# A change to a kernel

A Trainium2 kernel in raw Bass. Each change is traced through the code before it is run; then its result is given, and at the end why.

## The inputs

From the reference program:

~~~python
D_MODEL = 1024
BATCH = 1
SEQ = 1024
DEPTH = 2
N_META = 16
CONV_CH = 512
CONV_K = 31
ATT_HEADS = 8
HEAD_DIM = 64
ATT_WIDTH = ATT_HEADS * HEAD_DIM
IDX_HEADS = 8
IDX_DIM = 64
TOPK_MAX = 256
Q_BLOCK = 128
ROPE_THETA = 10000.0
AB_SPLIT_WIDTHS = (CONV_CH, CONV_CH, ATT_WIDTH, ATT_WIDTH, ATT_WIDTH, IDX_HEADS * IDX_DIM, IDX_DIM, IDX_HEADS)
RNN_WIDTH = 1280
RNN_BLOCKS = 10
RNN_BLOCK_W = RNN_WIDTH // RNN_BLOCKS
RNN_CONV_K = 4
RG_C = 8.0
N_GROUPS = 4
EXPERTS_PER_GROUP = 8
N_EXPERTS = N_GROUPS * EXPERTS_PER_GROUP
TOP_K_INNER = 2
D_EXPERT = 512
EXPERT_BLOCK = 128
LN_EPS = 1e-5
DN_ALPHA = (2 * DEPTH) ** 0.25
DN_BETA = (8 * DEPTH) ** -0.25
N_EVEN = (DEPTH + 1) // 2
N_ODD = DEPTH // 2
kernel_name = 'hybrid_conv_dsa_rglru_hmoe'
~~~

The reference program's inputs, by name, type and shape:

~~~text
x: float32 [1, 1024, 1024]
meta_tokens: float32 [16, 1024]
ab_w_in: float32 [1, 1024, 3144]
ab_conv_w: float32 [1, 31, 512]
ab_conv_b: float32 [1, 512]
ab_ln_g: float32 [1, 512]
ab_ln_b: float32 [1, 512]
ab_w_out: float32 [1, 1024, 1024]
c_w_in: float32 [1, 1024, 2560]
c_conv_w: float32 [1, 4, 1280]
c_conv_b: float32 [1, 1280]
c_gate_a_w: float32 [1, 10, 128, 128]
c_gate_a_b: float32 [1, 1280]
c_gate_x_w: float32 [1, 10, 128, 128]
c_gate_x_b: float32 [1, 1280]
c_lambda: float32 [1, 1280]
c_w_out: float32 [1, 1280, 1024]
moe_router_group_w: float32 [2, 1024, 4]
moe_router_group_b: float32 [2, 4]
moe_router_expert_w: float32 [2, 1024, 32]
moe_router_expert_b: float32 [2, 32]
moe_w_gate: float32 [2, 32, 1024, 512]
moe_w_up: float32 [2, 32, 1024, 512]
moe_w_down: float32 [2, 32, 512, 1024]
ln_mix_g: float32 [2, 1024]
ln_mix_b: float32 [2, 1024]
ln_ffn_g: float32 [2, 1024]
ln_ffn_b: float32 [2, 1024]
~~~

## The kernel

This version passes the check below. Parts that the changes do not touch are left out, as marked.

~~~python
from contextlib import ExitStack
import numpy as np
import concourse.bass as bass
from concourse import mybir
ALU = mybir.AluOpType
ACT = mybir.ActivationFunctionType
F32 = mybir.dt.float32
F32R = mybir.dt.float32r
BF16 = mybir.dt.bfloat16
I32 = mybir.dt.int32
U32 = mybir.dt.uint32
X = mybir.AxisListType.X
P = 128
# ... lines 14 to 16 left out
SEQ = 1024
T = META + SEQ
# ... lines 19 to 22 left out
CT = CONV_CH // P
# ... lines 24 to 28 left out
NG, EPG, NE = 4, 8, 32
# ... lines 30 to 32 left out
UNIT = P // 2
MAXU = (2 * T + NE * (UNIT - 1)) // UNIT
MAXC = -(-MAXU // 2)
# ... lines 36 to 48 left out
PH = 8
NPH = T // PH
SHIFTS = -(-(CONV_K + PH - 1) // PH)
CG = CONV_CH * PH // P
# ... lines 53 to 57 left out
C_ROW = C_IB + MAXC
# ... lines 59 to 63 left out
UNUSED = 4096
# ... lines 65 to 78 left out
    def __init__(self, eng, sem, base=0):
        self.eng, self.sem, self.base, self.n = eng, sem, base, 0
    def link(self, ins):
        self.n += 1
        ins.then_inc(self.sem, 1)
        self.eng.wait_ge(self.sem, self.base + self.n)
# ... lines 85 to 101 left out
    def sb(self, name, shape, dtype=F32, side=None):
        return self.stack.enter_context(self.nc.sbuf_tensor(name, shape, dtype, side=side))
    def ps(self, name, shape):
        return self.stack.enter_context(self.nc.psum_tensor(name, shape, F32))
    def sem(self, name):
        self.sems.append(self.nc.alloc_semaphore(name))
        return self.sems[-1]
# ... lines 109 to 112 left out
def project_pairs(nc, name, hT_hi, hT_lo, w_d, pair0, loops, act_step, step, last_step, steps, store, extra,
                  weights, beside, beside_act, prefetch, behind_act, behind_pool):
    with Ctx(nc) as c:
# ... lines 116 to 124 left out
        used, stored, finished = (c.sem(name + n) for n in ("_used", "_stored", "_finished"))
# ... lines 126 to 129 left out
        def _(sp):
            def load(p):
                for s in range(2):
                    sp.wait_ge(lo_done[s], p)
                    sp.dma_start(raw[:, s, :], w_d[bass.ds(p + pair0, 1), :, s, :].rearrange("a p n -> (a p) n")
                                 ).then_inc(w_loaded[s], 16)
            def store_pair(p):
                sp.wait_ge(used, p + 2)
                store(sp, tmp, p, stored)
            for s in range(2):
                sp.sem_inc(w_loaded[s], 16)
            sp.sem_inc(stored, STORE_INC)
# ... lines 142 to 151 left out
            sp.wait_ge(stored, STORE_INC * (n_stored + 1))
        @block.scalar
        def _(act):
# ... lines 155 to 162 left out
            for s in range(2):
                act.sem_inc(taken[s], 1)
                act.sem_inc(hi_done[s], 1)
            beside_act(act, 0)
            for kind, (a, b) in enumerate(loops):
# ... lines 168 to 176 left out
        def lows_and_steps(eng):
# ... lines 178 to 181 left out
            def work(kind, p, steps0):
# ... lines 183 to 187 left out
                if kind == 0:
                    eng.wait_ge(stored, p * STORE_INC + STORE_INC)
# ... lines 190 to 192 left out
            eng.sem_inc(used, 1)
            for s in range(2):
                eng.sem_inc(lo_done[s], 1)
            base = 0
            split_lo(1, 0)
            for kind, (a, b) in enumerate(loops):
# ... lines 199 to 229 left out
    first, last = min(-(-a // PH) * PH, b), b // PH * PH
    return [(i, j) for i, j in ((a, first), (first, last), (last, b)) if j > i]
def rotary_pairs(nc, name, hT_hi, hT_lo, w_pairs_d, pair0, loops, cs, rot_d, rot0, glu=None, **kw):
    def extra(c):
        return {"u": c.sb(name + "_u", [P, 2, TP]), "ro": c.sb(name + "_ro", [P, 2, TP])}
    def store(eng, t, r, stored):
        for h4 in range(4):
            eng.dma_start(rot_d[bass.ds(r + rot0, 1), h4, :, :, :].rearrange("a h p n -> (a p) h n"),
                          t["ro"][32 * h4:32 * h4 + 32, :, :]).then_inc(stored, 16)
# ... lines 239 to 254 left out
    def last_step(eng, gates, ps, p):
        tile = glu_tile(glu, p - loops[0][1])
        for j in range(3):
            for a, b in phase_runs(j * TC, min((j + 1) * TC, T)):
                r, n = a % PH, a // PH
                rows = min(PH, b - a)
                by_phase = lambda x: x.rearrange("p (n r) -> p r n", r=rows)
                last = eng.tensor_tensor(tile[:, r:r + rows, n:n + (b - a) // rows], by_phase(gates[:, a:b]),
# ... lines 263 to 281 left out
def index_and_gates(nc, hT_d, hT_hi, hT_lo, w_d, cs, cos_d, sin_d, small, const, logits, rot_d, stage, score, qi, glu, weights, relu_out):
# ... lines 283 to 290 left out
    with Ctx(nc) as c:
# ... lines 292 to 300 left out
        h_hi_done, h_lo_done, w_hi_done, w_lo_done, tile_mm, taken, turned, stored, cs_loaded, small_loaded, zeroed, chain = (
            c.sem("qki_" + n) for n in ("h_hi", "h_lo", "w_hi", "w_lo", "mm", "taken", "turned", "stored", "cs", "small", "zeroed", "chain"))
# ... lines 303 to 313 left out
        def _(sp):
# ... lines 315 to 325 left out
            def store(i):
                sp.wait_ge(turned, i + 1)
                for h4 in range(4):
                    sp.dma_start(rot_d[ROT_QI + ORDER_P[i], h4, :, :, :].rearrange("h p n -> p h n"), ro[32 * h4:32 * h4 + 32, :, :]
                                 ).then_inc(stored, 16)
# ... lines 331 to 349 left out
            sp.wait_ge(stored, STORE_INC)
# ... lines 351 to 354 left out
            sp.wait_ge(stored, 2 * STORE_INC)
# ... lines 356 to 360 left out
            sp.wait_ge(stored, 3 * STORE_INC)
# ... lines 362 to 442 left out
        def _(dve):
# ... lines 444 to 451 left out
            def rotate(i):
                cos, sin = cs[:, 0, :], cs[:, 1, :]
                dve.wait_ge(taken, 2 * i + 2)
                if i:
                    dve.wait_ge(stored, STORE_INC * i)
# ... lines 457 to 506 left out
            for n, (b, h0, heads) in enumerate(SCORE_UNITS):
# ... lines 508 to 608 left out
class Keys:
    STEPS = 3
    BEFORE = 2
    def __init__(self, c):
        self.thr, self.cand, self.cnt, self.need = (c.sb(n, [P, 8], U32) for n in ("thr", "cand", "cnt", "need"))
    def in_psum(self, c):
        ps = c.ps("key_ps", [P, 512])
        self.most, self.keep, self.bit = ps[:, 0:8], ps[:, 8:16].bitcast(U32), ps[:, 16:24].bitcast(U32)
    def search(self, dve, step, counted, act_counted, score, junk):
        thr, cand, keep, bit = self.thr[:, 0:NPICK], self.cand[:, 0:NPICK], self.keep[:, 0:NPICK], self.bit[:, 0:1]
        cnt = lambda a, b: self.cnt[:, a:b].bitcast(F32)
        ours = [(n, b) for n, b in enumerate(PICKED) if b not in ON_ACT]
        ch = Chain(dve, step)
        for n, b in enumerate(PICKED):
# ... lines 623 to 626 left out
        for i in range(KEY_BITS):
# ... lines 628 to 631 left out
            for k, (n, b) in enumerate(ours):
# ... lines 633 to 805 left out
    at, norm_at, k = [None] * N, [], 0
# ... lines 807 to 820 left out
UNIT_OF = {n: u for u, ns in enumerate(UNITS) for n in ns}
# ... lines 822 to 825 left out
GROUP_IN = {n: g for g, n in enumerate(GROUP_ROUNDS, FIRST_GROUPS)}
# ... lines 827 to 831 left out
def first_loads(pre, rot_d, band_d, band_loaded, loaded):
    b_raw = pre[:, 0:BAND_RING * SHIFTS * P].rearrange("p (s n) -> p s n", s=BAND_RING)
    raw = pre[:, RAW_AT:].rearrange("p (s n) -> p s n", s=2)
    def load_head(sp, h):
        for j, row in enumerate((ROT_Q, ROT_K)):
# ... lines 837 to 841 left out
def attention_and_conv(nc, first, band_loaded, loaded, const, v, score, oT, glu4, cb, lnp, a_d, aT, ahead, w_out_d):
    at, norm_at = group_order()
    turned_before = [sum(len(key_groups(b)) for _, b in STEPS[:n]) for n in range(N + 1)]
    with Ctx(nc) as d:
# ... lines 846 to 855 left out
        mean, half = d.sb("conv_mean", [P, NPH]), d.sb("conv_half", [P, 2 * CG])
# ... lines 857 to 869 left out
        stored = [d.sem(f"conv_stored{t}") for t in range(CT)]
# ... lines 871 to 887 left out
        def groups(n, early):
            part = slice(0, EARLY_GROUPS) if early else slice(EARLY_GROUPS, None)
            return list(enumerate(key_groups(STEPS[n][1]), at[n]))[part]
# ... lines 891 to 894 left out
        def _(sp):
# ... lines 896 to 912 left out
            def store_tile(t):
                sp.wait_ge(swished, t + 1)
                for r in range(PH):
                    sp.dma_start(a_d[P * t:P * (t + 1), :, :].rearrange("(g c) r n -> c g r n", c=GC)[:, :, r, :],
                                 glu4[GC * r:GC * (r + 1), W4 * t:W4 * (t + 1), PAD:]).then_inc(stored[t], 16)
            def load_tile(t):
                sp.wait_ge(stored[t], 16 * PH)
# ... lines 920 to 928 left out
        def _(pool):
            def split(h, part):
                s, j = h % 2, part // 2
                hi, lo, rows = ((qs, qs, slice(64, P)), (k_hi, k_lo, slice(0, P)))[j]
# ... lines 933 to 938 left out
                else:
                    pool.wait_ge(hi_done, 2 * (h - 1) + j + 1)
                    pool.tensor_tensor(lo[rows, s, :], raw[rows, j, :], hi[rows, s, :].bitcast(F32), ALU.subtract
                                       ).then_inc(lo_done, 1)
                    pool.wait_ge(lo_done, 2 * h + j + 1)
            def line(g):
                pool.wait_ge(turned_on, g + 1)
                pool.tensor_scalar(group(g), group(g), half[:, g:g + 1], half[:, CG + g:CG + g + 1], ALU.mult, ALU.add
                                   ).then_inc(lined, 1)
            pool.tensor_scalar(half[:], lnp[:], 0.5, None, ALU.mult).then_inc(halved, 1)
# ... lines 949 to 1050 left out
        def _(act):
# ... lines 1052 to 1054 left out
            def beside(n):
# ... lines 1056 to 1070 left out
                if 0 <= t < CT:
# ... lines 1072 to 1075 left out
                    for i in range(W4):
                        g = W4 * t + i
                        act.activation(spare[:, t % 2, i, :], group(g), ACT.Tanh, bias=half[:, CG + g:CG + g + 1],
                                       scale=half[:, g:g + 1]).then_inc(turned_on, 1)
# ... lines 1080 to 1087 left out
            def p_high(n, early):
# ... lines 1089 to 1091 left out
                for k, js in groups(n, early):
                    act.wait_ge(t_mm, k + 1)
                    rows = key_rows(n)
                    src = t_ps[k % 2][0:rows, 0:len(js) * P].rearrange("p (j q) -> p j q", q=P)[:, :, 0:q]
                    act.activation(pT[0:rows, n % 2, js[0]:js[-1] + 1, 0, 0:q], src, ACT.Copy).then_inc(p_hi_done, 1)
# ... lines 1097 to 1126 left out
        def _(dve):
# ... lines 1128 to 1135 left out
            def p_low(n, early):
# ... lines 1137 to 1139 left out
                for k, js in groups(n, early):
                    dve.wait_ge(p_hi_done, turned_before[n] + k - at[n] + 1)
                    rows = key_rows(n)
                    src = t_ps[k % 2][0:rows, 0:len(js) * P].rearrange("p (j q) -> p j q", q=P)[:, :, 0:q]
                    two = pT[0:rows, n % 2, js[0]:js[-1] + 1, :, 0:q]
# ... lines 1145 to 1219 left out
def layer_norm_rows(dve, ch, x, add_rows, between, stat, gb, q, out, out_free, var_done, root_done, normed, n):
    for j, a in enumerate(HALVES):
# ... lines 1222 to 1236 left out
class Picks:
    def __init__(self, c):
        self.oh = c.sb("pick_o", [P, 2, NB, NE], side=RIGHT)
        self.both, self.run = (c.sb("pick_" + n, [P, NB, NE], BF16, side=RIGHT) for n in ("both", "run"))
# ... lines 1241 to 1244 left out
    def work(self, c, name):
        self.g8, self.e8 = c.sb(name + "_pg8", [P, 8]), c.sb(name + "_pe8", [P, 8])
        self.g_at, self.e_at = c.sb(name + "_pga", [P, 8], U32), c.sb(name + "_pea", [P, 8], U32)
# ... lines 1248 to 1272 left out
        last = pe.matmul(out, self.tri[:, 0, :], self.both[:, b, :], start=True, stop=b == first)
# ... lines 1274 to 1277 left out
        sel, at, at_i = work
# ... lines 1279 to 1309 left out
def mix_out(nc, name, const, srcs, w_d, resid_d, gb_d, wr_d, rb_d, h_d, sum_d, logits, picks, first, ahead, first_parts, scratch=None):
# ... lines 1311 to 1317 left out
    def first_piece(i):
        at = next(at for at, (_, _, ks, _) in enumerate(src_tiles) if starts[i] < ks.stop)
# ... lines 1320 to 1329 left out
    with Ctx(nc) as c:
        S, H, A = ahead.split, len(ahead.homes), len(ahead.raw)
# ... lines 1332 to 1345 left out
        place_work = (c.sb(name + "_sel", [P, 2, NB, NE]), c.sb(name + "_at", [P, 2, NB]), c.sb(name + "_ati", [P, 2, NB], I32))
        var_done, root_done = c.sem(name + "_vd"), c.sem(name + "_rtd")
        p_loaded = c.sem(name + "_pl")
        r_loaded, stored = ([c.sem(name + f"_{what}{s}") for s in range(2)] for what in ("rl", "sd"))
# ... lines 1350 to 1357 left out
        def _(sp):
# ... lines 1359 to 1366 left out
            for n, b in enumerate(blocks):
# ... lines 1368 to 1371 left out
        def _(pool):
            for n, b in enumerate(blocks):
                pool.wait_ge(normed, 2 * n + 2)
                for dst in (h_d, sum_d):
                    pool.dma_start(dst[tok0(b) - row0:tok0(b) - row0 + toks(b), :], h2[n % 2][0:toks(b), :]).then_inc(stored[n % 2], 16)
            for s in range(2):
                pool.wait_ge(stored[s], 32 * len(blocks[s::2]))
        @block.scalar
        def _(act):
# ... lines 1381 to 1399 left out
            for n, b in enumerate(blocks):
# ... lines 1401 to 1411 left out
        def _(dve):
# ... lines 1413 to 1441 left out
            for n, b in enumerate(blocks):
# ... lines 1443 to 1454 left out
                def out_free():
                    if n >= 2:
                        dve.wait_ge(stored[n % 2], 32 * (n // 2))
# ... lines 1458 to 1461 left out
                dve.sem_inc(res_used, 1)
# ... lines 1463 to 1470 left out
        def _(pe):
            def product(n, beside=None):
# ... lines 1473 to 1478 left out
                for i, (k, j) in enumerate(order):
# ... lines 1480 to 1499 left out
            def router(n):
                q = toks(blocks[n])
                if n:
                    pe.wait_ge(l_done, n)
                for k in range(KC):
                    if k % 4 == 0:
                        pe.wait_ge(t_taken, 2 * n + k // 4 + 1)
                    last = pe.matmul(l_ps[0:q, 0:NL], hT[:, k, 0:q], wr[:, k, :], start=(k == 0), stop=(k == KC - 1))
                last.then_inc(l_mm, 1)
            def rank(n):
                pe.wait_ge(chosen, n + 1)
                if n:
                    pe.wait_ge(rank_read, n)
                picks.count(pe, rank_ps[:, 0:NE], blocks[n], first).then_inc(rank_mm, 1)
            product(0)
            pe.wait_ge(p_loaded, 64)
            for n in range(N - 1):
                last = n == N - 2
                def beside(i):
                    if i == TURN_AT:
                        if n:
                            rank(n - 1)
                        if not last:
                            turn(n)
                product(n + 1, beside)
                if last:
                    turn(n)
                router(n)
            turn(N - 1)
            router(N - 1)
EXPERT_CHUNK, EXPERT_CHUNKS = 2048, 6
BEFORE_CHANGE, BEHIND_CHANGE = slice(0, 2), slice(2, None)
SUM_CHUNKS, GAIN_CHUNK = (2, 3, 8, 9, 4), 5
KEPT_CHUNKS = SUM_CHUNKS + (GAIN_CHUNK,)
class Rest:
    def __init__(self, c, name, bank, sets):
        self.kept = c.sb(name + "_kept", [P, 4, EXPERT_CHUNK], F32R)
        self.bank = bank
        self.acc = [bank[:, 0:2, :], bank[:, 4:6, :]][0:sets]
    def y_hi(self, e):
        return self.kept[:, 0, e * D:(e + 1) * D]
    def y_lo(self, e):
        return self.kept[:, 2, e * D:(e + 1) * D]
    def place(self, e):
        return self.kept[:, 1 + 2 * e, 0:T]
    def products(self, pe, n, at, q, outputs):
        for j in range(2):
            for e in outputs:
                w, out = self.place(e)[:, at:at + q], self.acc[n % len(self.acc)][0:q, j, :]
                pe.matmul(out, w, self.y_hi(e)[:, HALVES[j]], start=e == 0, stop=False)
                last = pe.matmul(out, w, self.y_lo(e)[:, HALVES[j]], start=False, stop=e == 1)
        return last
class Sums:
    def __init__(self, c, name, raw, sum_d, gb_d, first, out0):
        self.raw, self.sum_d, self.gb_d, self.out0 = raw, sum_d, gb_d, out0
        self.blocks = list(range(first, NB))
        self.gains_loaded = c.sem(name + "gbl")
        self.loaded = [c.sem(name + f"xl{n}") for n in range(len(self.blocks))]
    def rows(self, n):
        return self.raw[0:toks(self.blocks[n]), KEPT_CHUNKS.index(SUM_CHUNKS[n // 2]), (n % 2) * D:(n % 2) * D + D]
    def gain(self, j):
        return self.raw[:, KEPT_CHUNKS.index(GAIN_CHUNK), j * D:(j + 1) * D]
    def load_gains(self, sp):
        for j in range(2):
            sp.dma_start(self.gain(j), self.gb_d[j:j + 1, :].broadcast_to([P, D])).then_inc(self.gains_loaded, 16)
    def load_rows(self, sp, part):
        for n in range(len(self.blocks))[part]:
            b = self.blocks[n]
            at = tok0(b) - self.out0
            sp.dma_start(self.rows(n), self.sum_d[at:at + toks(b), :]).then_inc(self.loaded[n], 16)
def experts(nc, name, const, picks, h_d, sum_d, wg_d, wu_d, wd_d, first, kept_raw, sums, rest=None):
    NCH = EXPERT_CHUNKS
    nb = NB - first
    B = slice(first, NB)
    n_tok = T if first == 0 else SEQ
    HALF = (slice(0, UNIT), slice(UNIT, P))
    with Ctx(nc) as c:
        own_chunks = [i for i in range(2 * NCH) if i not in KEPT_CHUNKS]
        own_raw = c.sb(name + "own", [P, len(own_chunks), EXPERT_CHUNK])
        raw = [kept_raw[:, KEPT_CHUNKS.index(i), :] if i in KEPT_CHUNKS else own_raw[:, own_chunks.index(i), :] for i in range(2 * NCH)]
# ... lines 1580 to 1586 stand in the diff
        g_c, g_e, oh, tmp, at_p, over, is_l, is_h = t3("_gc", NG), picks.g_e, picks.oh, picks.gap, picks.at_p, picks.over, picks.is_l, picks.is_h
        gs, m1 = c.sb(name + "_gs", [P, NB, 1]), c.sb(name + "_m1", [P, NB, 1])
        sel = c.sb(name + "_sel", [P, 2, NB, NE])
        nblk, pend, pst, one32, below = (c.sb(name + n, [P, NE]) for n in ("_nb", "_pe", "_ps", "_o3", "_be"))
        cnt_i, half_i, half_f = c.sb(name + "_ci", [P, NE], I32), c.sb(name + "_hi", [P, 1], I32), c.sb(name + "_hf", [P, 1])
        start_of, at_r, at_b = c.sb(name + "_so", [P, 2, NB]), c.sb(name + "_ar", [P, 2, NB]), c.sb(name + "_ab", [P, 2, NB, 2])
        at_i = c.sb(name + "_ai", [P, 2, NB], I32)
        in_b, is_pf = c.sb(name + "_inb", [P, 2, NB, 2, MAXC], BF16), c.sb(name + "_ispf", [P, 2, NB, UNIT])
        wide_done = c.sem(name + "_wide")
        gates, is_g, by_slot = t3("_gates", 2), c.sb(name + "_isg", [P, 2, NB, 2, MAXC]), c.sb(name + "_bys", [P, MAXC])
        pair_i, tok_i = c.sb(name + "_pair", [P, MAXC], I32), c.sb(name + "_tok", [P, MAXC], I32)
        N_AT, H_AT, E_AT, R_AT = 0, 1, 2, 2 + MAXU
        of_blk, row = c.sb(name + "_ofb", [P, 1]), c.sb(name + "_row", [1, R_AT + MAXU])
        meta_i = c.sb(name + "_meta", [1, R_AT + MAXU], I32)
        bank = c.ps(name + "banks", [P, 8, 512]) if rest is None else rest.bank
        g_ps, u_ps, ht_ps = (bank[:, i, :] for i in (2, 3, 6))
        y_ps, xt_ps = bank[:, 0:2, :], bank[:, 4:6, :]
        landed = [c.sem(name + f"_landed{i}") for i in range(2 * NCH)]
        chain, act_sem, count_mm, rank_mm, rank_read, placed, hot_b, slots_mm, blk_done, blk_mm, listed, indexed, hot_g, by_slot_mm, by_slot_done = (
            c.sem(name + n) for n in ("_c", "_a", "_cm", "_m", "_rr", "_pld", "_hb", "_sm", "_bd", "_bm", "_ls", "_in", "_hg", "_bym", "_byd"))
        primed, x_half = c.sem(name + "_primed"), c.sem(name + "_xhf")
# ... lines 1608 to 1614 stand in the diff
        block = c.block()
        def last_y(e, j):
            return y_ps[:, j, :] if e == 0 else (g_ps, u_ps)[j][:]
        def columns_but_two(eng):
            eng.wait_ge(listed, 1)
            return eng.snap(eng.value_load(meta_i[0:1, N_AT:N_AT + 1], min_val=NE // 2 - 2, max_val=MAXC - 2))
        @block.sync
        def _(sp):
            def load(i, s, e, new=None, into=None):
                into = NCH * s + (i if into is None else into)
                r = 4 if i < 4 else 2
                w, at = (wg_d, wu_d, wd_d)[i // 2], (i % 2) * r
                src = w[bass.ds(e, 1), :, :].rearrange("a (p c) n -> (a p) c n", p=P)[:, at:at + r, :]
                dst = raw[into].rearrange("p (c n) -> p c n", c=r)
                if new is None:
                    sp.dma_start(dst, src).then_inc(landed[into], 16)
                else:
                    sp.dma_start(dst, src, cond=new).then_inc(landed[into], 16)
            def expert_of(u):
                return sp.value_load(meta_i[0:1, bass.ds(u + E_AT, 1)], min_val=0, max_val=NE - 1)
            def reload(chunks, g):
                e = [expert_of(u) for u in (g, g + half)]
                new = [sp.value_load(meta_i[0:1, bass.ds(u + R_AT, 1)], min_val=0, max_val=1) for u in (g, g + half)]
                for i in chunks:
                    sp.wait_ge(used[i], g)
                    for s in range(2):
                        load(i, s, e[s], new[s])
            for i in range(NCH):
                load(i, 0, 0)
            m = columns_but_two(sp)
            half = sp.snap(sp.value_load(meta_i[0:1, H_AT:H_AT + 1], min_val=NE // 2, max_val=MAXC))
            e = expert_of(half)
            for i in range(NCH):
                load(i, 1, e)
            reload(WG + WU, 1)
            reload(WG + WU, 2)
            reload(WD, 1)
            with sp.Fori(2, m + 1) as g:
                reload(WG + WU, g + 1)
                reload(WD, g)
            e = [expert_of(u) for u in (m + 1, m + 1 + half)]
            for i in WD:
                sp.wait_ge(used[i - 4], m + 2)
                for s in range(2):
                    load(i, s, e[s], into=i - 4)
# ... lines 1660 to 1669 stand in the diff
                sums.load_gains(sp)
        @block.gpsimd
        def _(pool):
# ... lines 1673 to 1688 stand in the diff
            pool.memset(x[:], 0.0).then_inc(x_zero, 1)
            pool.wait_ge(x_zero, 2)
            pool.wait_ge(indexed, 1)
            gather(tok_i[:, 0:1]).then_inc(x_in, 16)
            pool.wait_ge(primed, 16)
            pool.sem_inc(y_free, 1)
            pool.wait_ge(x_tr, 1)
            gather(tok_i[:, 1:2]).then_inc(x_in, 16)
            pool.wait_ge(x_tr, 2)
            gather(tok_i[:, 2:3]).then_inc(x_in, 16)
            m = columns_but_two(pool)
            before_m = pool.snap(m - 1)
            with pool.Fori(0, before_m) as g:
                pool.wait_ge(x_tr, g + 3)
                pool.tensor_copy(ix[:], tok_i[:, bass.ds(g + 3, 1)]).then_inc(ix_done, 1)
                pool.wait_ge(ix_done, g + 1)
                pool.sem_inc(ix_taken, 1)
                gather(ix[:, 0:1]).then_inc(x_in, 16)
# ... lines 1707 to 1725 stand in the diff
        def _(act):
            def take_x(g):
                act.wait_ge(x_tr, g + 1)
                act.activation(xt[:, 0:4, :].rearrange("p k n -> p (k n)"), xt_ps[:, 0, :], ACT.Copy).then_inc(xt_first, 1)
            def silu(g):
                act.wait_ge(g_mm, g + 1)
                act.activation(sg[:], g_ps[:], ACT.Silu).then_inc(sg_done, 1)
            def take_h(g):
                act.wait_ge(h_tr, g + 1)
                act.activation(ht[:].rearrange("p k n -> p (k n)"), ht_ps[:], ACT.Copy).then_inc(ht_done, 1)
            def take_y(g):
                act.wait_ge(y_mm, g + 1)
                act.wait_ge(y_free, g + 1)
                act.activation(y[:], y_ps[:].rearrange("p a n -> p (a n)"), ACT.Copy, scale=by_slot[:, bass.ds(g, 1)]).then_inc(y_taken, 1)
            def turn(g):
                take_h(g)
                silu(g + 1)
                take_x(g + 2)
                take_y(g)
            def last_turn(m):
                take_h(m)
                silu(m + 1)
                act.wait_ge(h_tr, m + 2)
                act.activation(xt[:, 0:FE // P, :].rearrange("p k n -> p (k n)"), ht_ps[:], ACT.Copy).then_inc(ht_done, 1)
                if rest is None:
                    take_y(m)
                    act.wait_ge(y_mm, m + 2)
                    for j, ps in enumerate((g_ps, u_ps)):
                        ins = act.activation(x[:, 512 * j:512 * j + 512], ps[:], ACT.Copy, scale=by_slot[:, bass.ds(m + 1, 1)])
                    ins.then_inc(y_taken, 1)
                else:
                    act.wait_ge(kept, 1)
                    for e in range(2):
                        act.wait_ge(y_mm, m + 1 + e)
                        for j in range(2):
                            act.activation(rest.y_hi(e)[:, HALVES[j]], last_y(e, j), ACT.Copy, scale=gate2[:, e:e + 1]).then_inc(kept_hi, 1)
            act.activation(g_c[:, B, :], g_e[:, B, :], ACT.Exp).then_inc(act_sem, 1)
            act.activation(tmp[:, B, :], tmp[:, B, :], ACT.Exp).then_inc(act_sem, 1)
            act.wait_ge(x_half, 1)
            act.activation(xt[:, 0:4, :].rearrange("p k n -> p (k n)"), xt_ps[:, 0, :], ACT.Copy).then_inc(xt_first, 1)
            act.wait_ge(placed, 1)
            for j in range(2):
                act.activation(is_pf[:, j, B, :], is_h[:, j, B, :], ACT.Sign, scale=-1.0).then_inc(wide_done, 1)
            silu(0)
            act.wait_ge(u_mm, 1)
            take_x(1)
            m = columns_but_two(act)
            with act.Fori(0, m) as g:
                turn(g)
            last_turn(m)
        @block.vector
        def _(dve):
            ch = Chain(dve, chain)
            link = ch.link
            def grid(t, j, Bs):
                m = 2 * (Bs.stop - Bs.start)
                return (const[:, C_IB:C_IB + MAXC].rearrange("p (a n) -> p a n", a=1).broadcast_to([P, m, MAXC]),
                        at_b[:, j, Bs, :].rearrange("p b (s n) -> p (b s) n", n=1).broadcast_to([P, m, MAXC]),
                        t[:, j, Bs, :, :].rearrange("p b s n -> p (b s) n"))
            def units_of(Bs):
                link(dve.scalar_tensor_tensor(at_b[:, :, Bs, 0], start_of[:, :, Bs], float(UNIT), over[:, :, Bs], ALU.mult, ALU.add))
                link(dve.tensor_scalar(at_b[:, :, Bs, 1], at_b[:, :, Bs, 0], half_f[:, 0:1], None, ALU.subtract))
                for j in range(2):
                    ib, of, out = grid(in_b, j, Bs)
                    dve.tensor_tensor(out, ib, of, ALU.is_equal).then_inc(hot_b, 1)
            def route():
                early, late = slice(first, NB - LATE), slice(NB - LATE, NB)
                link(dve.memset(one32[:], 1.0))
                dve.wait_ge(count_mm, 1)
                link(dve.tensor_scalar(cnt_i[:], xt_ps[:, 1, 0:NE], float(UNIT - 1), None, ALU.add))
                link(dve.tensor_scalar(cnt_i[:], cnt_i[:], 6, None, ALU.arith_shift_right))
                link(dve.tensor_scalar(nblk[:], cnt_i[:], 1.0, None, ALU.max))
                link(dve.tensor_tensor_scan(pend[:], one32[:], nblk[:], 0.0, ALU.mult, ALU.add))
                link(dve.tensor_scalar(half_i[:], pend[:, NE - 1:NE], 1.0, None, ALU.add))
                link(dve.tensor_scalar(half_i[:], half_i[:], 1, None, ALU.arith_shift_right))
                link(dve.tensor_scalar(half_f[:], half_i[:], float(UNIT), None, ALU.mult))
                link(dve.tensor_tensor(pst[:], pend[:], nblk[:], ALU.subtract))
                link(dve.tensor_tensor(sel[:, :, B, :], oh[:, :, B, :], pst[:].rearrange("p (j b e) -> p j b e", j=1, b=1).broadcast_to(
                    [P, 2, nb, NE]), ALU.mult))
                link(dve.tensor_reduce(start_of[:, :, B], sel[:, :, B, :], X, ALU.add))
                units_of(early)
                dve.wait_ge(rank_mm, 1)
                picks.place(dve, link, const, (sel, at_r, at_i), xt_ps[:, 0, 0:LATE * NE], late, first, rank_read, 1, placed)
                units_of(late)
                link(dve.tensor_scalar(below[:], pend[:], const[:, C_ROW:C_ROW + 1], None, ALU.is_le))
                dve.tensor_reduce(of_blk[:], below[:], X, ALU.add).then_inc(blk_done, 1)
                dve.wait_ge(slots_mm, 1)
                link(dve.tensor_scalar(pair_i[:], ht_ps[:, 0:MAXC], float(UNUSED), None, ALU.add))
                dve.tensor_scalar(tok_i[:], pair_i[:], 1, None, ALU.logical_shift_right).then_inc(indexed, 1)
                dve.wait_ge(blk_mm, 1)
                link(dve.tensor_scalar(row[0:1, E_AT:E_AT + MAXU], u_ps[0:1, 0:MAXU], float(NE - 1), None, ALU.min))
                link(dve.tensor_scalar(row[0:1, N_AT:N_AT + 1], half_i[0:1, :], -2.0, None, ALU.add))
                link(dve.tensor_copy(row[0:1, H_AT:H_AT + 1], half_i[0:1, :]))
                link(dve.memset(row[0:1, R_AT:R_AT + 1], 1.0))
                link(dve.tensor_tensor(row[0:1, R_AT + 1:R_AT + MAXU], row[0:1, E_AT + 1:E_AT + MAXU],
                                       row[0:1, E_AT:E_AT + MAXU - 1], ALU.not_equal))
                dve.tensor_copy(meta_i[:], row[:]).then_inc(listed, 1)
            def gate_values():
                dve.wait_ge(act_sem, 2)
                link(dve.tensor_reduce(gs[:, B, :], g_c[:, B, :], X, ALU.add))
                link(dve.reciprocal(gs[:, B, :], gs[:, B, :]))
                link(dve.tensor_scalar(m1[:, B, :], tmp[:, B, :], 1.0, None, ALU.add))
                link(dve.reciprocal(m1[:, B, :], m1[:, B, :]))
                link(dve.scalar_tensor_tensor(gates[:, B, 0:1], m1[:, B, :], 1.0 / ALPHA, gs[:, B, :], ALU.mult, ALU.mult))
                link(dve.tensor_tensor(gates[:, B, 1:2], gates[:, B, 0:1], tmp[:, B, :], ALU.mult))
                if first == 0:
                    link(dve.tensor_scalar(gates[:, 0, :], gates[:, 0, :], const[:, C_META:C_META + 1], None, ALU.mult))
                for j in range(2):
                    ib, of, out = grid(is_g, j, B)
                    link(dve.tensor_tensor(out, ib, of, ALU.is_equal))
                    by_row = is_g[:, j, B, :, :].rearrange("p b s n -> p b (s n)")
                    dve.tensor_tensor(by_row, by_row, gates[:, B, j:j + 1].broadcast_to([P, nb, 2 * MAXC]), ALU.mult).then_inc(hot_g, 1)
            def slot_gates():
                dve.wait_ge(by_slot_mm, 1)
                dve.tensor_copy(by_slot[:], y_ps[:, 0, 0:MAXC]).then_inc(by_slot_done, 1)
            def take_x(g):
                dve.wait_ge(x_tr, g + 1)
                dve.tensor_copy(xt[:, 4:8, :].rearrange("p k n -> p (k n)"), xt_ps[:, 1, :]).then_inc(xt_second, 1)
            def hidden(g):
                dve.wait_ge(sg_done, g + 1)
                dve.wait_ge(u_mm, g + 1)
                if not (isinstance(g, int) and g == 0):
                    dve.wait_ge(h_tr, g)
                dve.tensor_tensor(hid[:].rearrange("p (c r) -> p c r", r=P), sg[:].rearrange("p (r c) -> p c r", r=P),
                                  u_ps[:].rearrange("p (r c) -> p c r", r=P), ALU.mult).then_inc(hid_done, 1)
            def turn(g):
                hidden(g + 1)
                take_x(g + 2)
            def last_turn(m):
                hidden(m + 1)
                if rest is not None:
                    keep(m)
            def keep(m):
                at = Chain(dve, at_chain)
                dve.tensor_copy(gate2[:], by_slot[:, bass.ds(m, 2)]).then_inc(kept, 1)
                at.link(dve.tensor_copy(tok_f[:], tok_i[:, bass.ds(m, 2)]))
                for e in range(2):
                    at.link(dve.tensor_scalar(tok_n[:, e, :], const[:, C_IB:C_IB + 2 * (NB - 1):2], -1.0, tok_f[:, e:e + 1], ALU.mult, ALU.add))
                    dve.tensor_tensor(rest.place(e)[:, 0:SEQ].rearrange("p (n j) -> p n j", j=P),
                                      const[:, C_I128:C_I128 + P].rearrange("p (n j) -> p n j", n=1).broadcast_to([P, NB - 1, P]),
                                      tok_n[:, e, :].rearrange("p (n j) -> p n j", j=1).broadcast_to([P, NB - 1, P]), ALU.is_equal
                                      ).then_inc(kept, 1)
                for e in range(2):
                    for j in range(2):
                        dve.wait_ge(kept_hi, 2 * e + j + 1)
                        dve.scalar_tensor_tensor(rest.y_lo(e)[:, HALVES[j]], last_y(e, j), gate2[:, e:e + 1],
                                                 rest.y_hi(e)[:, HALVES[j]].bitcast(F32), ALU.mult, ALU.subtract).then_inc(kept, 1)
                dve.wait_ge(kept, 7)
            route()
            gate_values()
            take_x(0)
            hidden(0)
            slot_gates()
            dve.wait_ge(u_mm, 1)
            take_x(1)
            m = columns_but_two(dve)
            with dve.Fori(0, m) as g:
                turn(g)
            last_turn(m)
        @block.tensor
        def _(pe):
            def both(out, stat, chunk, a, start, stop):
                for s in range(2):
                    last = pe.matmul(out[HALF[s], :], stat[:, HALF[s]], raw[NCH * s + chunk][:, a], start=start, stop=stop)
                return last
            def weights_of(i, g):
                for s in range(2):
                    pe.wait_ge(landed[NCH * s + i], g * 16 + 16)
            def transpose_x(g):
                pe.wait_ge(x_in, g * 16 + 16)
                if not (isinstance(g, int) and g == 0):
                    pe.wait_ge(xt_first, g)
                    pe.wait_ge(xt_second, g)
                for k in range(KC):
                    last = pe.transpose(xt_ps[:, k // 4, (k % 4) * P:(k % 4) * P + P], x[:, k:D:KC],
                                        const[:, C_ID:C_ID + P])
                    if k == 3 and isinstance(g, int) and g == 0:
                        last.then_inc(x_half, 1)
                last.then_inc(x_tr, 1)
            def transpose_h(g):
                pe.wait_ge(hid_done, g + 1)
                if not (isinstance(g, int) and g == 0):
                    pe.wait_ge(ht_done, g)
                for k in range(4):
                    last = pe.transpose(ht_ps[:, k * P:(k + 1) * P], hid[:, k * P:(k + 1) * P], const[:, C_ID:C_ID + P])
                last.then_inc(h_tr, 1)
            def up(i, g):
                ps = (g_ps, u_ps)[i // 2]
                if i < 2:
                    pe.wait_ge((xt_first, xt_second)[i], g + 1)
                weights_of(i, g)
                for k in range(4 * (i % 2), 4 * (i % 2) + 4):
                    last = both(ps, xt[:, k, :], i, slice((k % 4) * FE, (k % 4 + 1) * FE), k == 0, k == KC - 1)
                last.then_inc(used[i], 1)
            def down(g, beside=None):
                pe.wait_ge(ht_done, g + 1)
                if not (isinstance(g, int) and g == 0):
                    pe.wait_ge(y_taken, g)
# ... lines 1924 to 1932 left out
            def last_down(m):
                pe.wait_ge(ht_done, m + 2)
                for k in range(FE // P):
# ... lines 1936 to 1938 left out
                    for j, ps in enumerate((g_ps, u_ps)):
                        a = slice((k % 2) * D + j * 512, (k % 2) * D + j * 512 + 512)
                        last = both(ps, xt[:, k, :], i, a, k == 0, k == 3)
                last.then_inc(y_mm, 1)
# ... lines 1943 to 1958 left out
            def slots(j, b, start, stop):
                for table, opens, ends in ((is_l, start, False), (is_h, False, stop)):
                    for s in range(2):
                        last = pe.matmul(ht_ps[HALF[s], 0:MAXC], table[:, j, b, :], in_b[:, j, b, s, :], start=opens, stop=ends)
# ... lines 1963 to 1983 left out
            for j in range(2):
                pe.wait_ge(hot_g, j + 1)
                pe.wait_ge(wide_done, j + 1)
                for b in range(first, NB):
                    for s in range(2):
                        last = pe.matmul(y_ps[HALF[s], 0, 0:MAXC], is_pf[:, j, b, :], is_g[:, j, b, s, :], start=j == 0 and b == first,
# ... lines 1990 to 1999 left out
            down(m, beside=lambda: transpose_h(pe.snap(m + 1)))
# ... lines 2001 to 2030 left out
def combine(nc, name, const, sums, out_d, hT_hi, hT_lo, beside, odd):
    blocks, x = sums.blocks, sums.rows
    N = len(blocks)
    with Ctx(nc) as c:
# ... lines 2035 to 2037 left out
        stored = c.sem(name + "so")
# ... lines 2039 to 2048 left out
        def _(sp):
            sums.load_rows(sp, BEHIND_CHANGE)
            beside(sp)
            for n, b in enumerate(blocks):
                at = tok0(b) - sums.out0
                sp.wait_ge(normed, n + 1)
                sp.dma_start(out_d[at:at + toks(b), :], x(n)).then_inc(stored, 16)
            sp.wait_ge(stored, 16 * N)
# ... lines 2057 to 2144 left out
def last_norm(nc, name, const, sums, rest, out_d):
    blocks, x = sums.blocks, sums.rows
    N = len(blocks)
    with Ctx(nc) as c:
# ... lines 2149 to 2151 left out
        stored, bias_in, gain_in, eps_in, acc_mm, added, mean_done, square_done, root_done, scales, gained, scaled, normed, last_normed = (
# ... lines 2153 to 2159 left out
        def _(sp):
            for n in (*range(N - 3), N - 2, N - 3, N - 1):
# ... lines 2162 to 2165 left out
                sp.dma_start(out_d[P * n:P * n + P, :], x(n)).then_inc(stored, 16)
            sp.wait_ge(stored, 16 * N)
# ... lines 2168 to 2238 left out
def gates_in(n):
    if n in LAST_GATES:
        done = sum(len(steps) for m, steps in LAST_GATES.items() if m < n)
        return {step: (RT - 1, done + i) for i, step in enumerate(LAST_GATES[n])}
# ... lines 2243 to 2245 left out
def gated_recurrence(nc, const, hT_hi, hT_lo, w_pairs_d, odd, wab, wab_loaded, rp, gate, ahead, w_out_d):
    B_A, B_X, LAM, CB, CW = 0, RT, 2 * RT, 3 * RT, 4 * RT
    NT, NU = len(ODD_TILES), len(GATE_UNITS)
    with Ctx(nc) as c:
# ... lines 2250 to 2257 left out
        conv_d, gate_mm, sig_d, act_d, e_d, sq_d, ix_d, h_d, y_d = (
            c.sem("rg_" + n) for n in ("cd", "mm", "sg", "ad", "ed", "sq", "ix", "h", "y"))
        block = c.block()
        @block.sync
        def _(sp):
            for n, (t, s) in enumerate(ODD_TILES):
# ... lines 2264 to 2301 left out
        def _(act):
# ... lines 2303 to 2314 left out
            def sigmoids(t):
                if t >= 2:
                    act.wait_ge(h_d, t - 1)
                for i, (j, a0, n) in enumerate(GATE_UNITS):
# ... lines 2319 to 2363 left out
        def _(dve):
# ... lines 2365 to 2394 left out
            for n, by in enumerate((8.0, -8.0, -16.0)):
# ... lines 2396 to 2433 left out
def trunk(nc, A, out):
# ... lines 2435 to 2439 left out
    with Ctx(nc, part=True) as g:
# ... lines 2441 to 2507 left out
        with Ctx(nc, part=True) as c:
            with Ctx(nc) as d:
                with Ctx(nc) as e:
# ... lines 2511 to 2519 left out
                    def load_odd(sp):
                        for n, (t, s) in enumerate(ODD_TILES[:2]):
# ... lines 2522 to 2533 left out
def lay_out(i):
# ... lines 2535 to 2543 left out
    def rotary(m):
        m4 = m.reshape(D, HEADS, 2, 32)
        return [tuple(m4[:, 4 * t:4 * t + 4, half, :].reshape(D, P) for half in range(2)) for t in range(2)]
    ki_wi = [np.tile(ki[:, 32 * half:32 * half + 32], (1, 4)) for half in range(2)]
# ... lines 2548 to 2566 left out
    const[:, C_IB:C_IB + MAXC] = UNIT * np.arange(MAXC)
    const[:, C_ROW] = r
    const[:, C_META] = r < META
    for first in range(2):
        for b in range(first, NB):
            for j in range(2):
                at = 2 * (first * NB + b) + j
                const[:, C_PAIR + at] = np.where(r < toks(b), 2 * (tok0(b) - tok0(first)) - UNUSED, 0)
# ... lines 2575 to 2611 left out
~~~

## The check

Each version is built for the chip and then run in the instruction-level simulator with its race detector on. The run must end, and the outputs must be finite and agree with the reference within bounds. A version can fail by a data race, a semaphore race, a deadlock, NaN or inf, wrong values, a read of memory that it has not written, or a refusal by the build. The simulator fills memory that was never written with NaN and refuses most reads of bytes that still belong to an earlier tile.

## Change 1, to the kernel above

~~~diff
--- before.py
+++ after.py
@@ -1580,7 +1580,7 @@
         x, xt = c.sb(name + "x", [P, D]), c.sb(name + "xt", [P, KC, P])
         sg, hid, ht = c.sb(name + "sg", [P, FE]), c.sb(name + "hid", [P, FE]), c.sb(name + "ht", [P, FE // P, P])
         y = c.sb(name + "y", [P, D])
-        ix, sx = c.sb(name + "ix", [P, 1], I32), c.sb(name + "sx", [P, 1], I32)
+        ix, sx = c.sb(name + "ix", [P, 1], I32), c.sb(name + "sx", [P, 2], I32)
         tok_f, tok_n, gate2 = c.sb(name + "_tf", [P, 2]), c.sb(name + "_tn", [P, 2, NB - 1]), c.sb(name + "_g2", [P, 2])
         def t3(n, w):
             return c.sb(name + n, [P, NB, w])
@@ -1608,7 +1608,8 @@
         x_zero, ix_done, sx_done, ix_taken, sx_taken, x_in, x_tr, xt_first, xt_second, g_mm, u_mm, sg_done, hid_done, h_tr, ht_done = (
             c.sem(name + n) for n in ("_xz", "_ix", "_sx", "_ixt", "_sxt", "_x_in", "_x_tr", "_xt1", "_xt2", "_g_mm", "_u_mm", "_sg", "_hid",
                                       "_h_tr", "_ht"))
-        y_mm, y_taken, y_stored, y_free = (c.sem(name + n) for n in ("_y_mm", "_y_taken", "_y_stored", "_y_free"))
+        y_mm, y_taken, y_half, y_free = (c.sem(name + n) for n in ("_y_mm", "_y_taken", "_y_half", "_y_free"))
+        y_stored = [c.sem(name + f"_y_stored{s}") for s in range(2)]
         kept_hi, kept, at_chain = c.sem(name + "_kh"), c.sem(name + "_kd"), c.sem(name + "_atc")
         used = [c.sem(name + "_us0"), g_mm, c.sem(name + "_us2"), u_mm, c.sem(name + "_us4"), y_mm]
         WG, WU, WD = (0, 1), (2, 3), (4, 5)
@@ -1660,10 +1661,10 @@
             if rest is None:
                 sp.wait_ge(used[5], m + 1)
                 sums.load_gains(sp)
-                sp.wait_ge(y_stored, m * 16 + 32)
+                sp.wait_ge(y_stored[1], m * 16 + 32)
                 sums.load_rows(sp, BEFORE_CHANGE)
             else:
-                sp.wait_ge(y_stored, m * 16)
+                sp.wait_ge(y_stored[1], m * 16)
                 sp.wait_ge(used[3], m + 2)
                 sums.load_rows(sp, slice(0, 8))
                 sp.wait_ge(used[5], m + 1)
@@ -1673,16 +1674,19 @@
             def gather(at, rows=x):
                 return pool.indirect_dma_start(rows[:], None, h_d, bass.IndirectOffsetOnAxis(at.bitcast(U32), 0),
                                                bounds_check=n_tok - 1, oob_is_err=False)
-            def scatter(g):
-                at = pool.snap(g)
+            def scatter(g, rows=y):
+                at, stored = pool.snap(g), pool.snap(g * 16 + 16)
                 pool.wait_ge(y_taken, g + 1)
-                pool.tensor_copy(sx[:], tok_i[:, bass.ds(at, 1)]).then_inc(sx_done, 1)
-                pool.wait_ge(sx_done, g + 1)
+                for s, half in enumerate(HALF):
+                    pool.tensor_copy(sx[half, s:s + 1], tok_i[half, bass.ds(at, 1)]).then_inc(sx_done, 1)
+                pool.wait_ge(sx_done, 2 * g + 2)
                 pool.sem_inc(sx_taken, 1)
-                pool.indirect_dma_start(sum_d, bass.IndirectOffsetOnAxis(sx[:, 0:1].bitcast(U32), 0), y[:], None,
-                                        bounds_check=n_tok - 1, oob_is_err=False, compute_op=ALU.add).then_inc(y_stored, 16)
-                pool.wait_ge(y_stored, g * 16 + 16)
-                pool.sem_inc(y_free, 1)
+                for s in range(2):
+                    pool.indirect_dma_start(sum_d, bass.IndirectOffsetOnAxis(sx[:, s:s + 1].bitcast(U32), 0), rows[:], None,
+                                            bounds_check=n_tok - 1, oob_is_err=False, compute_op=ALU.add).then_inc(y_stored[s], 16)
+                    pool.wait_ge(y_stored[s], stored)
+                    pool.sem_inc((y_half, y_free)[s], 1)
+            pool.memset(sx[:], UNUSED)
             pool.memset(ix[:], 0).then_inc(x_zero, 1)
             pool.wait_ge(x_zero, 1)
             gather(ix[:, 0:1], y).then_inc(primed, 16)
@@ -1707,19 +1711,9 @@
                 scatter(g)
             scatter(before_m)
             if rest is None:
-                last = pool.snap(m + 1)
-                pool.wait_ge(x_tr, m + 2)
-                pool.tensor_copy(ix[:], tok_i[:, bass.ds(last, 1)]).then_inc(ix_done, 1)
                 scatter(m)
-                pool.wait_ge(ix_done, m)
-                pool.sem_inc(ix_taken, 1)
-                pool.wait_ge(y_taken, m + 2)
-                pool.sem_inc(sx_taken, 1)
-                pool.indirect_dma_start(sum_d, bass.IndirectOffsetOnAxis(ix[:, 0:1].bitcast(U32), 0), x[:], None,
-                                        bounds_check=n_tok - 1, oob_is_err=False, compute_op=ALU.add).then_inc(y_stored, 16)
+                scatter(m + 1, x)
                 pool.drain()
-                pool.wait_ge(y_stored, m * 16 + 32)
-                pool.sem_inc(y_free, 1)
             else:
                 pool.drain()
         @block.scalar
~~~

### Trace

**Step 1. The hunks in order.**
- `sx` grows from `[P, 1]` to `[P, 2]` I32: 4 more bytes per partition.
- Semaphore `y_stored` becomes a list of two, and `y_half` is new: two more semaphores.
- On SP, both waits on `y_stored` become waits on `y_stored[1]`, with the same values `m * 16 + 32` and `m * 16`.
- `scatter` gains a `rows` parameter, snaps `stored`, copies `tok_i` into `sx` by halves, issues two accumulating indirect DMAs with a wait after each, and increments `y_half` and then `y_free`.
- `pool.memset(sx[:], UNUSED)` is new, at the head of the Pool stream.
- The tail for `rest is None` loses its `x_tr` wait, the `ix` copy, the `ix_done` wait, the single scatter of `x` and the closing wait. It gains `scatter(m + 1, x)`.

**Step 2. Which rows each DMA writes.** `HALF = (slice(0, UNIT), slice(UNIT, P))`, with UNIT = 64. Copy s=0 fills `sx[0:64, 0]` and copy s=1 fills `sx[64:128, 1]`. The other parts, `sx[64:128, 0]` and `sx[0:64, 1]`, hold UNUSED = 4096 from the memset, and no later line writes them. `bounds_check=n_tok - 1` is 1039 or 1023, with `oob_is_err=False`, so 4096 is dropped. DMA 0 therefore adds partitions 0 to 63 and DMA 1 adds 64 to 127. Each row is added once and none is lost. Padding slots keep token 4096 >> 1 = 2048, also above the bound.

**Step 3. Are the unused parts of `sx` written before the first DMA reads them?** The memset carries no increment. It is followed on Pool by `pool.memset(ix[:], 0).then_inc(x_zero, 1)` and `pool.wait_ge(x_zero, 1)`. The Trainium skill's GPSIMD page gives each core 16 fixed partitions and says a core starts N+1 after finishing its share of N. Completion of the `ix` memset needs all eight cores, so each has finished its share of `sx`. The DMA is issued far behind that wait.

The copies overwrite memset bytes in the same partitions, hence on the same cores, and also after the wait. Partition starts 0 and 64 are whole core groups, and no Pool instruction here reads another core's partitions. The write-after-write and the read are both ordered.

**Step 4. Does `sx_done` count correctly?** Each scatter gives two increments. Trip g=0 waits for 2, g=1 for 4, and g=5 for 12. With m = 14, the last scatter, g = 15, waits for 32, and 16 scatters have given 32. The scatters are g = 0 to m-2 in the loop (`Fori(0, before_m)`), then m-1 through `before_m`, then m and m+1: no number is skipped. Both increments come from Pool and only both together meet the wait.

**Step 5. Is `sx` overwritten while a DMA still reads its indices?** Scatter g+1 copies after `pool.wait_ge(y_stored[s], stored)` has passed for s=0 and s=1 of scatter g. `stored` is 16 at g=0 and 32 at g=1. Each list element gets one 16 per scatter, so 16(g+1) is the full sum of all DMAs so far on that semaphore. No later DMA on it can be in flight during the wait. Giving each half its own semaphore also keeps the other half's partial increments out of the count.

**Step 6. Do the two accumulates collide?** The DMA page warns that an accumulating DMA loses additions beside another access of the same bytes, and that an index repeated within one DMA keeps one addend. A token can sit in both halves under two experts. Here DMA 1 is issued only after `y_stored[0]` reaches its full count, so such a token is added twice in sequence. The gathers in flight touch `h_d`, not `sum_d`. The order holds.

**Step 7. `y` and `y_free`.** ACT `take_y(g)` waits `y_free >= g + 1`. The first 1 comes after `primed`. Scatter 0 raises it to 2 only at s=1, because `(y_half, y_free)[s]` picks `y_half` for s=0. So ACT's second write of `y` comes after both DMAs have read it. The printed lines show no waiter on `y_half`; an increment without a waiter blocks nothing. Pool waits `y_taken >= g + 1`, which ACT gives without needing scatter g. No cycle appears.

**Step 8. The tail with `x`.** `scatter(m + 1, x)` waits `y_taken >= m + 2`. ACT gives m+1 through `take_y(0..m)` and one more on the second half of `x`, a total of m+2. The first activation into `x` has no increment, but the PSUM page calls ScalarE's queue strict FIFO, and the increment stands on the last instruction.

Does dropping `pool.wait_ge(x_tr, m + 2)` expose `x`? That wait only protected the now absent `ix` copy. ACT overwrites `x` after `y_mm >= m + 2`, behind the last down products, which themselves lie behind the transposes of `x`.

`ix_done` now ends at m-1; its only other wait, `g + 1` in the loop, reaches m-1 at g = m-2. No wait is left without its increment.

**Step 9. Indices.** MAXU = (2080 + 2016) // 64 = 64 and MAXC = 32. `columns_but_two` bounds m at 30, so column m+1 is at most 31, inside `tok_i`. `pool.wait_ge(indexed, 1)` precedes every read of `tok_i`.

**Step 10. SP waits.** For `rest is None`, m+2 scatters give `y_stored[1]` 16m+32, exactly the waited value. For the other branch, m scatters give 16m. `y_stored[0]` needs no SP wait: Pool issues each second DMA only after the first has landed, so the second count implies the first. `sum_d` is complete when `load_rows` reads it.

**Step 11. Legality and names.** The Pool copies are I32 SBUF to I32 SBUF with one column, and start on 4-byte bounds. `sx[:, s:s + 1]` as an index column has the same form as `tok_i[:, 1:2]`, already used by `gather`. `rows=y` is bound after `y` is created. The second DMA's wait reuses the snapped `stored`, so the register value cannot go stale. Register use rises by a few snaps and semaphores by two; the totals and the allocator are in omitted lines and cannot be formed here. The 4-byte growth is negligible.

**Step 12. Weighing.** No fault was met. The riskiest new access is the DMA read of `sx`, whose unused parts rest on a memset without its own increment; `pool.wait_ge(x_zero, 1)` behind the following Pool memset closes it. Some doubt remains over unseen uses of the old `y_stored` name and over Pool registers. The forecast is that the version should pass.

Verdict before the run: it passes the check (chance of passing: 86 in 100).

### Result

The version failed with a data race.

~~~text
RaceCondition: Serialization hazard (Pool instruction with Q7 core 4 reading SBUF partitions 64-79 then Pool instruction with Q7 core 0 reading SBUF partitions 64-79): the earlier instruction completes at semaphore $153 >= 64 and engine Pool has only waited for $153 >= 48 when the current instruction issues; two Q7 cores both reading, or both writing, the same 16 SBUF partitions at the same time can corrupt data and hang the Pool engine (seen on trn2 hardware). Make the Pool engine wait for the earlier instruction's completion before it issues the current one.
Earlier instruction:
I-9335 :  PL DMACopy out=[dt.float32@e0x_set:[[1024, 128], [1, 1024]]] in=[dt.float32@h1_set:[[1024, 1040], [1, 1024]], dt.uint32@e0ix_set:[[1, 128], [1, 1]], R[Pool_val_1039_9333]] queue=qPoolDynamic mode=Copy oob_is_err=False cce_op=AluOpType.bypass single_packet=False ant_dge_precooked=False  update:S[e0_x_in]+=16
Current instruction:
I-9342 :  PL TensorCopy out=[dt.int32@e0sx_set+129:[[2, 64], [1, 1]]] in=[dt.int32@e0_tok_set:R[Pool_tmp_9347][[32, 64], [1, 1]]]  update:S[e0_sx]++1
~~~

## Trying a fix

Both core numbers belong to the SBUF reads: the gather's core 4 reads partitions 64-79 of `ix`, and the copy's core 0 reads those of `tok_i`. The change's `for s, half in enumerate(HALF)` copy starts at partition 64 for s=1; a Pool compute instruction counts its cores from that start, so core 0 takes 64-79. Three gathers precede the loop, so the one at g=0 is the fourth: complete at `x_in` 64. Its `x_tr` wait, g+3=3, proves only three, or 48. `sx_done` says nothing of it. A repair can supply the completion of each loop gather, 16(g+4), before `scatter(g)`. The loop is the place: inside `scatter` that formula at m-1 would ask for 16(m+3), while only m+2 gathers exist. After the loop no gather is issued, so the later scatters are covered.

~~~diff
--- before.py
+++ after.py
@@ -1709,4 +1709,5 @@
                 pool.sem_inc(ix_taken, 1)
                 gather(ix[:, 0:1]).then_inc(x_in, 16)
+                pool.wait_ge(x_in, g * 16 + 64)
                 scatter(g)
             scatter(before_m)
~~~

At g=0 the wait is 64, exactly the missing count, and at g=m-2 it is 16(m+2), the total of all gathers. A gather needs nothing further once issued, so no cycle arises. Copies s=0 and s=1 touch different partitions, and every scatter DMA is waited for before the next copy. The risk left is a hidden second fault: core 0 also writes `sx[64:128]` after the full `sx` memset, which has no increment of its own, or Pool registers. Chance of passing: 80 in 100.

The patched version passed the check.

The pass confirms that each loop gather was the unwaited neighbour of the s=1 copy. The patch cures that pair, though it was not run on a chip. It holds the s=0 copy too, and gives up the overlap of each loop gather with the scatter behind it. "Three gathers precede the loop" and "only m+2 gathers exist" hold for `x_in` alone: the gather into `y` counts on `primed`. The try's risk sentence is also off on cores: core 0 writes only partitions 64 to 79 of `sx[64:128]`, and cores 1 to 3 write the rest.

## Why change 1 failed

The rule that decides the case is a settled one, and the message shows it: a Pool compute instruction counts its Q7 cores from its operand's start partition, not from partition 0 of SBUF. Before the change, the `sx[:]` copy covered all partitions from 0, so each core kept its own 16, and its program order protected them with the gather still in flight. A chip is exposed too: the message says such reads can corrupt data and hang the Pool engine.

The trace in hindsight. Step 3 went wrong. It said "Partition starts 0 and 64 are whole core groups, and no Pool instruction here reads another core's partitions", which assumed that partitions 64 to 127 always belong to cores 4 to 7. It therefore also mislabelled the s=1 copy as running "on the same cores" as the memset; that ordering still holds, but through the `x_zero` wait, and the patched version passed with it unchanged.

The step examined only the memset as a neighbour. The printed loop puts a gather immediately before `scatter(g)`, and the failing version had no Pool wait on `x_in` behind it; with `HALF[1]` starting at 64, that pair was visible.

Step 6 looked at gathers only for `h_d` and left out their reads of `ix`. Step 11 checked dtype and byte alignment of the copies, and did not ask which core serves each start partition. Step 12 consequently said that no fault was met, and ranked the DMA read of `sx` as the riskiest new access, where the s=1 copy was the faulty one. The counts in steps 4, 9 and 10 recount correctly.

To carry over. For every Pool compute instruction, map the cores from its operand's own start partition. Where a Pool DMA or instruction still in flight uses the same 16 partitions through another core, both reading or both writing, check that Pool waits for its completion first.
